# A change to a kernel

A Trainium2 kernel in Tile. Each change is traced through the code before it is run; then its result is given, and at the end why.

## The inputs

From the reference program:

~~~python
D_MODEL = 1024
BATCH = 1
SEQ = 256
DEPTH = 2
N_MIXERS = 2
HEAD_DIM = 128
GDN_HEADS = D_MODEL // HEAD_DIM
GDN_CONV = 4
GDN_CHUNK = 64
NSA_Q_HEADS = D_MODEL // HEAD_DIM
NSA_KV_HEADS = NSA_Q_HEADS // 4
CMP_LEN = 32
CMP_STRIDE = 16
SLC_BLOCK = 64
SLC_TOPK = 16
WINDOW = 512
NSA_Q_BLOCK = 64
MEM_TOKENS = 256
MEM_HEADS = 4
NUM_BUCKETS = 32
MAX_DISTANCE = 128
D_FF = ((8 * D_MODEL // 3 + 255) // 256) * 256
FFN_CONV = 3
MEM_WIDTH = MEM_HEADS * HEAD_DIM
MIX_WIDTH = D_MODEL + MEM_WIDTH
GDN_COLS = 4 * GDN_HEADS * HEAD_DIM + 2 * GDN_HEADS
NSA_KV_WIDTH = NSA_KV_HEADS * HEAD_DIM
NSA_COLS = NSA_Q_HEADS * HEAD_DIM + 6 * NSA_KV_WIDTH + 3 * NSA_Q_HEADS
N_GDN = (DEPTH + 1) // 2
N_NSA = DEPTH // 2
EPS = 1e-6
GRID_W = 64
CTX_LEN = 256
HEAD_DIM_2 = 64
ATTN_WIDTH = D_MODEL // 2
N_Q_HEADS = ATTN_WIDTH // HEAD_DIM_2
N_KV_HEADS = 2
Q_GROUP = N_Q_HEADS // N_KV_HEADS
KV_WIDTH = N_KV_HEADS * HEAD_DIM_2
ATTN_SCALE = HEAD_DIM_2 ** -0.5
Q_BLOCK = 128
N_MOD = 9
def setup_inputs(seed=0):
    out = dict(first_inputs(seed))
    for name, value in second_inputs(seed + 1).items():
        if name != "x":
            out[name + "_2"] = value
    return out
def setup_inputs(seed=0):
    import zlib
    import numpy as np
    out = dict(_drawn_inputs(seed))
    spreads = {}
    factors = {'norm_mix_w': 3.047,
     'norm_ffn_w': 2.767,
     'mem_norm_w': 8.0,
     'gdn_norm_w': 4.857,
     'nsa_cmp_pos_k': 8.0,
     'nsa_cmp_pos_v': 10.825,
     'ffn_conv_b': 4.04,
     'ctx_2': 5.216,
     'b_mod_2': 3.765,
     'qk_norm_g_2': 8.0,
     'pool_scale_2': 5.241,
     'v_norm_g_2': 5.536,
     'b_sp_2': 5.444,
     'rel_bias': 2.908}
    for name, (base, spread) in spreads.items():
        noise = np.random.default_rng([zlib.crc32(name.encode()), seed]).standard_normal(out[name].shape)
        drawn = base * np.exp(spread * noise) if base else spread * noise
        out[name] = __import__('jax').numpy.asarray(drawn.astype(out[name].dtype))
    for name, factor in factors.items():
        out[name] = (out[name] * factor).astype(out[name].dtype)
    return out
~~~

## The kernel

This version passes the check below. Parts that the changes do not touch are left out, as marked.

~~~python
# ... lines 1 to 5 stand in the diff
from concourse import mybir
from concourse._compat import with_exitstack
F32 = mybir.dt.float32
F32R = mybir.dt.float32r
BF16 = mybir.dt.bfloat16
AF = mybir.ActivationFunctionType
OP = mybir.AluOpType
AX = mybir.AxisListType
P = 128
D = 1024
S = 256
KD = D // P
DFF = 2816
NFC = DFF // 256
# ... lines 20 to 23 left out
def shape_constants():
# ... lines 25 to 38 left out
    cc = np.stack([co, co], 2).reshape(S, 64)
# ... lines 40 to 43 left out
    for g, w in enumerate((2, 4, 8, 16)):
        lo, hi = np.clip(t - w // 2, 0, S), np.clip(t + w // 2, 0, S)
# ... lines 46 to 57 left out
def bc(ap, dim, n):
    return ap.unsqueeze(dim).to_broadcast([*ap.shape[:dim], n, *ap.shape[dim:]])
def view(ap, shape):
    names = "abcd"[:len(shape)]
    return ap.rearrange(f"p ({' '.join(names)}) -> p {' '.join(names)}", **dict(zip(names[1:], shape[1:])))
# ... lines 63 to 70 left out
def play(gens):
    for g in gens:
        next(g, None)
def pipeline(items, first, second, ahead):
    done = []
# ... lines 76 to 80 left out
class Cols:
    def __init__(self, hi, lo):
        self.hi, self.lo = hi, lo
        self.rest = []
    def finish(self):
        while self.rest:
            self.rest.pop(0)()
# ... lines 88 to 93 left out
        self.load, self.w = load, None
# ... lines 95 to 98 left out
class Net:
    def __init__(self, ctx, tc, a, out):
        self.ctx, self.tc, self.nc, self.a, self.out = ctx, tc, tc.nc, a, out
        pool = lambda name, **k: ctx.enter_context(tc.tile_pool(name=name, **k))
        self.cst = pool("cst", bufs=1)
        self.wp = pool("wp", bufs=3)
        self.pg = pool("pg", bufs=20)
        self.scp = pool("scp", bufs=8)
        self.sm = pool("sm", bufs=4)
        self.mp = pool("mp", bufs=2)
        self.ps = pool("ps", bufs=8, space=bass.MemoryType.PSUM)
        self.dr = pool("dr", bufs=1, space=bass.MemoryType.DRAM)
        self.n = 0
        self.fill = None
        self.hold = None
    def page(self, name, shape=(1024,), dt=F32):
        self.n += 1
        t = self.pg.tile([P, 1024], dt, tag="pg", name=f"{name}{self.n}")
        n = int(np.prod(shape))
        return t[:, :n] if len(shape) == 1 else view(t[:, :n], shape)
    def sc(self, dt=F32):
        self.n += 1
        return self.scp.tile([P, 512], dt, tag="sc", name=f"sc{self.n}")
    def small(self, tag, n, bufs=None):
        self.n += 1
        return self.sm.tile([P, n], F32, tag=tag, name=f"{tag}{self.n}", bufs=bufs)
    def bank(self, tag="ps"):
        self.n += 1
        return self.ps.tile([P, 512], F32, tag=tag, bufs=7 if tag == "ps" else 1, name=f"{tag}{self.n}")
    def cols(self, name):
        mk = lambda s: [self.page(name + s, (4, S), F32R) for _ in range(2)]
        return Cols(mk("h"), mk("l"))
    def first_constants(self):
        nc = self.nc
        self.c3 = self.cst.tile([P, 384], F32, name="c3")
        nc.sync.dma_start(self.c3[:, 0:128], self.a["cst"][:, 0:128])
# ... lines 135 to 140 stand in the diff
        nc.vector.memset(self.phalf, 0.5)
        self.vec = self.cst.tile([P, 512], F32, name="vec")
        self.vcol = {}
        self.vectors([("norm_mix_w", 16)], 3 * P + 88)
    def vectors(self, group, c0):
# ... lines 146 to 148 left out
        for name, n in group:
            if name[-1] in "01" and name.startswith("ffn_conv"):
                src = a[name[:-1]][int(name[-1])]
            else:
                src = a[name]
            nc.sync.dma_start(t[r:r + n], src.flatten().rearrange("(r c) -> r c", c=P))
            self.vcol[name] = c0 + r
            r += n
        ps = self.bank()
        self.tr(ps[:, :r], t[:r], self.ident[:r, :r])
        nc.vector.tensor_copy(self.vec[:, c0:c0 + r], ps[:, :r])
    def constants(self):
        nc = self.nc
        nc.sync.dma_start(self.c3[:, 128:384], self.a["cst"][:, 128:384])
        self.eye4 = self.cst.tile([P, 32], F32, name="eye4")
        nc.vector.tensor_reduce(self.eye4, self.ident.rearrange("p (j b) -> p b j", j=4), axis=AX.X, op=OP.add)
        self.ones = self.cst.tile([P, 4], F32, name="ones")
        nc.vector.memset(self.ones, 1.0)
        for i, group in enumerate([
# ... lines 168 to 180 left out
    def w(self, src, shape, pages=False):
        self.n += 1
        kk, n = shape
# ... lines 184 to 189 left out
        if pages:
            hi, lo = ([self.page("w", (1024,), F32R) for _ in range(2)] for _ in range(2))
        else:
            hi, lo = (self.wp.tile([P, 2048], F32R, tag=f"w{x}", name=f"w{x}{self.n}")[:, :kk * n] for x in "hl")
            hi, lo = ([x[:, i * kk * n // 2:(i + 1) * kk * n // 2] for i in range(2)] for x in (hi, lo))
# ... lines 195 to 202 left out
        hi, lo = ([y for x in xs for y in ([x[:, k * n:(k + 1) * n] for k in range(kk // 2)])] for xs in (hi, lo))
# ... lines 204 to 206 left out
    def split(self, hi, lo, src):
        self.nc.scalar.activation(hi, src, AF.Copy)
        self.nc.vector.tensor_tensor(lo, src, hi.bitcast(F32), op=OP.subtract)
    def held(self):
        return nullcontext() if self.hold is None else self.tc.issue_after(self.hold)
    def mm(self, *a, **k):
        self.last = self.nc.tensor.matmul(*a, **k).ins
    def tr(self, *a, **k):
        self.last = self.nc.tensor.transpose(*a, **k).ins
    def step(self, n=1):
        if self.fill is not None:
            with self.tc.issue_after(self.last):
                for _ in range(n):
                    next(self.fill, None)
    def steps(self):
# ... lines 222 to 225 left out
        mm = self.mm
        mm(out, l[0], r[0], start=start, stop=False)
        mm(out, l[0], r[1], start=False, stop=False)
        mm(out, l[1], r[0], start=False, stop=stop)
# ... lines 230 to 250 left out
    def norm_t(self, x, t, outs, ss=None, later=False):
# ... lines 252 to 278 left out
        ps = self.bank()
# ... lines 280 to 283 left out
    def wcols(self, src, c0, n, pages=False):
# ... lines 285 to 303 left out
        for _ in self.feature_steps(*args):
            pass
    def w512(self, src, c0, pages=False):
        return [self.w(src[q * 512:(q + 1) * 512, c0:c0 + 512].rearrange("(k p) c -> p k c", p=P), [4, 512], pages)
                for q in range(2)]
    def token_steps(self, src, c0, h, consume, w=None, halves=False):
        w = self.w512(src, c0) if w is None else w
        for t in range(2):
            ps = self.bank()
            for k in range(KD):
                self.mm3(ps, h.k(k, slice(t * P, (t + 1) * P)), w[k // 4][k % 4], k == 0, k == KD - 1)
                if halves and k == 3:
                    yield
            consume(t, ps)
            yield
    def token_rows(self, *args):
        for _ in self.token_steps(*args):
            pass
    def tail_rows(self, src, c0, n, h):
        nc = self.nc
        hw = (n + 512) // 2
        banks = [[self.bank() for _ in range(2)] for _ in range(2)]
        for q in range(4):
            w = self.w(src[q * 256:(q + 1) * 256, c0:c0 + 2 * hw].rearrange("(k p) c -> p k c", p=P), [2, 2 * hw])
# ... lines 328 to 334 left out
        qm = self.page("qm", (4, S))
# ... lines 336 to 340 left out
            tp = self.transpose4([row[:, i * P:(i + 1) * P] for i in range(4)])
            nc.scalar.activation(qm[:, :, t * P:(t + 1) * P], view(tp, (4, P)), AF.Copy)
        return small, qm
# ... lines 344 to 350 stand in the diff
            h = hs[s][t]
            for k in range(2):
                cs = slice(c * 512, (c + 1) * 512)
                self.mm3(acc[s, t][c], (h[0][:, k], h[1][:, k]), self.wk(w, k, cs),
                         i == 0 and k == 0, i == nk - 1 and k == 1)
        def run(i, w, hs, t):
            for s in range(streams):
                if i == 0:
                    acc[s, t] = [self.bank("fill" if s and t and c else "ps") for c in range(2)]
                for c in range(2):
                    half(i, w, hs, t, s, c)
                    yield
        for i in range(nk):
# ... lines 364 to 370 stand in the diff
            if 0 < i < nk - 2:
                yield from run(*pend.pop(0), 1)
            if ahead is not None and i == nk - 3:
                ahead.start()
        done(0, 0, acc[0, 0])
        for s in range(streams):
            for c in range(2):
                for p in pend:
                    half(*p, 1, s, c)
                    yield
            if s == 0:
                done(0, 1, acc[0, 1])
        self.late = [lambda s=s, t=t: done(s, t, acc[s, t]) for s in range(1, streams) for t in range(2)]
    def rows2(self, i, wsrc):
# ... lines 385 to 394 stand in the diff
            vb = [self.bank() for _ in range(2)]
            for t in range(2):
                ps = self.bank()
                for g in range(2):
                    self.xs(w[g], hs[0], t, ps[:, g * S:(g + 1) * S])
                if not t:
                    self.step()
                    hs[0].finish()
                    self.step()
# ... lines 404 to 407 left out
                def turn(t=t, row=row):
                    for g in range(2):
                        for f in range(2):
                            self.tr(vb[g][:, f * S + t * P:f * S + (t + 1) * P],
                                    row[:, (2 * g + f) * P:(2 * g + f + 1) * P], self.ident)
# ... lines 413 to 419 stand in the diff
            gates, vals, w = [None] * n, [None] * n, [None] * 2
            order = [(half, s) for half in range(2) for s in reversed(range(n))]
            if g == 0:
                order.sort(key=lambda x: -x[1])
            for half, s in order:
                if half and g in early:
                    vals[0] = early[g]
                    continue
                if w[half] is None:
                    w[half] = self.wcols(w_up, half * DFF + g * 256, 256)
                ps = self.bank()
                for f in range(2):
# ... lines 432 to 437 stand in the diff
                y = gates[s] = self.sc()
                if conv is None:
                    nc.scalar.activation(y, ps, AF.Silu)
                    continue
                cw, cb = conv
                for f in range(2):
# ... lines 444 to 446 left out
                    for j in (1, 0):
                        d = 2 - j
                        nc.vector.scalar_tensor_tensor(y_[:, d:], p_[:, :S - d], tap(j), y_[:, d:],
# ... lines 450 to 462 stand in the diff
        for t in range(2):
            m = self.page("m")
            self.nc.sync.dma_start(m, self.a["mem"][0, t * P:(t + 1) * P])
            self.norm_t(m, t, [(self.v("mem_norm_w", layer * 8, 8), None, h)], None, True)
        return h
    def mem_kv(self, layer, h):
        nc = self.nc
        km, vm = self.page("km", (4, S)), self.page("vm", (2, 512))
        src = self.a["mem_w_kv"][layer]
        keys = self.feature_steps(src, 0, 512, h,
                                  lambda f0, ps: nc.scalar.activation(km[:, f0:f0 + 2], view(ps, (2, S)), AF.Copy))
        def steps():
            yield from keys
            yield from self.token_steps(src, 512, h, lambda t, ps: nc.scalar.activation(vm[:, t], ps, AF.Copy))
        return (km, vm), steps()
    def mem_attend(self, qm, kv):
        nc = self.nc
        km, vm = kv
        out = [self.page("mo", (2, 4, P), F32R) for _ in range(2)]
        def unit(t, hp):
# ... lines 483 to 487 left out
            yield
# ... lines 489 to 491 left out
            yield
# ... lines 493 to 499 left out
    def softmax(self, s):
        nc = self.nc
        _, a, n = s.shape
# ... lines 503 to 511 left out
    def gdn(self, h, first):
        nc, a = self.nc, self.a
        mm = self.mm
        tt, ts, stt = nc.vector.tensor_tensor, nc.vector.tensor_scalar, nc.vector.scalar_tensor_tensor
        src = a["gdn_w_in"][0]
        G = 4
# ... lines 518 to 530 left out
        hv, beta, x, e, zz, q2, g, gc, egc, negc, kd, c, nk, aq = (gs[:, i * 16:(i + 1) * 16] for i in range(14))
# ... lines 532 to 560 left out
        def conv_steps(j, nm):
            dst = [self.page(nm, (8, P)) for _ in range(2)]
            def conv(f0, ps):
# ... lines 564 to 577 left out
        def unit(n, hg):
            heads = range(hg * G, hg * G + G)
            hs = slice(hg * G, hg * G + G)
# ... lines 581 to 615 left out
        def levels():
            two = [self.mp.tile([P, 2048], F32, tag="mraw", name=f"lev{i}") for i in range(2)]
# ... lines 618 to 694 left out
            yield
# ... lines 696 to 703 left out
        play([ks] * 4)
        hm = self.mem_norm(0)
        play([ks] * 4)
        decays()
        qT, qs = conv_steps(0, "q")
        play([qs] * 3)
        hm.rest.pop(0)()
        play([qs] * 3)
        hm.finish()
        play([qs] * 2)
        u00, u01, u10, u11 = (unit(*u) for u in units)
        kvm, kv = self.mem_kv(0, hm)
        play([kv, kv, u00, kv, kv, u00, u10, kv, u10, u01, kv, u01])
# ... lines 717 to 720 left out
        play([vs, u11, m0, vs, u11, m1, vs, lv, m0, u00, vs, lv, m1, u10, m0, vs, lv, m2, m1, vs, lv, m3, m2, vs,
              lv, m3, u01, vs, lv, m2, u11, m3, z1, lv, u00, u10, z1, lv, u01, u11, lv, z1, lv, lv, z1, lv, lv])
        flat = lambda x: x.rearrange("p a b -> p (a b)")
        KD_, NKV, U = flat(kT[0]), [flat(x) for x in vT], LT
        state, os_ = {}, {}
# ... lines 726 to 732 stand in the diff
                    for i, p_, s_ in zip(heads, four(ps), four(state[hg])):
                        mm(p_, kT[n][:, i], s_, start=True, stop=True)
                    for i, p_, r_ in zip(heads, four(ps), four(grp(NKV[n], hg))):
                        stt(r_, p_, negc[:, n * 8 + i:n * 8 + i + 1], r_, op0=OP.mult, op1=OP.add)
                yield
            for hg, heads in hgs:
                py = self.bank()
                for p_, l_, r_ in zip(four(py), four(grp(U[n], hg)), four(grp(NKV[n], hg))):
                    mm(p_, l_, r_, start=True, stop=True)
                y = ys[hg] = self.sc()
                nc.scalar.activation(y, py, AF.Copy)
            yield
            for hg, heads in hgs:
                if not n:
# ... lines 747 to 754 stand in the diff
                if n:
                    ps = self.bank()
                    for i, p_, s_ in zip(heads, four(ps), four(state[hg])):
                        mm(p_, qT[n][:, i], s_, start=True, stop=True)
                    tt(blk(o), blk(ps), bc(egc[:, n * 8 + hg * G:n * 8 + hg * G + G], 2, P), op=OP.mult)
                po = self.bank()
                for p_, l_, r_ in zip(four(po), four(grp(AT[n], hg)), four(ys[hg])):
                    mm(p_, l_, r_, start=True, stop=True)
                if n:
                    tt(o, o, po, op=OP.add)
                else:
                    nc.vector.tensor_copy(o, po)
                yield
        def output(n, hg):
            o = os_[n, hg]
            aqu = aq[:, n * 8 + hg * G:n * 8 + hg * G + G]
# ... lines 771 to 776 left out
            tt(blk(o), blk(o), bc(f, 2, P), op=OP.mult)
            tt(o, o, z[hg][:, n], op=OP.mult)
            yield
            po = self.transpose4(four(o))
            nw = self.v("gdn_norm_w", 0, 1)
            hi, lo = (m[:, hg * G:(hg + 1) * G] for m in mix[n])
            nc.scalar.activation(hi, blk(po), AF.Copy, scale=nw)
            stt(lo, blk(po), nw, hi.bitcast(F32), op0=OP.mult, op1=OP.subtract)
        for _ in chunk(0):
# ... lines 786 to 796 left out
    def nsa_bias(self):
# ... lines 798 to 800 left out
        ps = self.bank()
# ... lines 802 to 805 left out
        self.rows = []
        for i in range(3):
            r = self.page("R")
            src = bass.AP(tensor=scratch.tensor, offset=scratch.offset + i * P, ap=[[1, P], [512, 8], [1, P]])
# ... lines 810 to 819 left out
    def compress(self, kc, pos, w1, w2, feature_major, o):
# ... lines 821 to 829 left out
        ps = self.bank()
        for hf in range(2):
# ... lines 832 to 834 left out
            for l in range(16):
                j = l % 4
                self.mm(ps[32 * j:32 * j + 32, :P], flat[:, hf * 16 + l], raw[:, l],
                                 start=hf == 0 and l < 4, stop=hf == 1 and l >= 12, tile_position=(0, 32 * j))
# ... lines 839 to 842 left out
        yield
        ps = self.bank()
        self.mm(ps[:, :32], part, self.eye4, start=True, stop=True)
        hid = self.sc()[:, :30]
        nc.scalar.activation(hid, ps[:, :30], AF.Silu)
        yield
        ps = self.bank()
        if feature_major:
            self.mm(ps[:, :30], w2t, hid, start=True, stop=True)
            nc.vector.tensor_copy(o, ps[:, :30])
            return
        for g in range(2):
            self.mm(ps[:15, g * P:(g + 1) * P], hid[:, g * 15:(g + 1) * 15], w2t, start=True, stop=True)
        nc.vector.tensor_copy(o, ps[:15, :256])
    def nsa_ahead(self):
        return Ahead(lambda: [self.wcols(self.a["nsa_w_in"][0], c0, 256, True) for c0 in (1792, 2304)])
    def nsa(self, h, first):
        nc, a = self.nc, self.a
        mm = self.mm
        tt, ts = nc.vector.tensor_tensor, nc.vector.tensor_scalar
        src = a["nsa_w_in"][0]
        two = lambda ps: view(ps, (2, S))
# ... lines 865 to 870 stand in the diff
            nc.scalar.activation(vt[:, :, t], view(ps, (2, S)), AF.Copy)
        hm = self.mem_norm(1)
        kcv = self.page("kcv", (2, 2, S))
        self.feature_rows(src, D, 512, h, lambda f0, ps: nc.scalar.activation(kcv[:, f0 // 2], two(ps), AF.Copy))
        cv = self.page("cv")
        kc, vc = cv[:, 0:30], cv[:15, 256:512]
        ck, cv = (self.compress(kcv[:, i], self.v("nsa_cmp_pos_" + x, 0, 32), a["nsa_cmp_w1_" + x][0],
                                a["nsa_cmp_w2_" + x][0], not i, o) for i, (x, o) in enumerate((("k", kc), ("v", vc))))
        kc, vc = view(kc, (2, 15)), view(vc, (2, P))
        ksw = self.page("ksw", (2, 2, S))
        ks, kw = (self.feature_steps(src, c0, 256, h, lambda f0, ps, j=j: nc.scalar.activation(
            ksw[:, :, j], two(ps), AF.Copy)) for c0, j in ((1536, 0), (2048, 1)))
        play([ck, cv, ks])
        hm.finish()
        play([ks, ck, kw, ck, cv, kw, ck, cv, ks, kw])
        kvm, kv = self.mem_kv(1, hm)
        play([kv] * 6 + [cv])
        gates, qm = self.tail_rows(src, 2560, 24, h)
        gates = gates.rearrange("p t c -> p (t c)")
        nc.scalar.activation(gates, gates, AF.Exp, scale=-1.0)
        ts(gates, gates, 1.0, None, op0=OP.add)
        nc.vector.reciprocal(gates, gates)
        gates = view(gates, (2, 8, 3))
        bias = self.bias
        qT = [self.page("q", (4, S)) for _ in range(2)]
        def queries(g):
            return self.feature_steps(src, g * 512, 512, h, lambda f0, ps: nc.scalar.activation(
                qT[g][:, f0:f0 + 2], two(ps), AF.Copy, scale=P ** -0.5))
        mix = [None, None]
        def unit(t, g):
            tok = slice(t * P, (t + 1) * P)
            nk = (t + 1) * P
            hs = slice(4 * g, 4 * g + 4)
# ... lines 904 to 958 left out
            pend, first = (vc[:, g], pt[:15]), True
            po = None
            for j in range(2):
                for k in range(t + 1):
# ... lines 963 to 968 left out
                    pend, first = (vt[:, j, k, g * P:(g + 1) * P], pt), False
# ... lines 970 to 972 left out
        for _ in queries(0):
# ... lines 974 to 980 left out
    def mixed(self, layer, mix, mo, done, ahead, between={}):
        order = (4, 5, 0, 1, 2, 3)
        def lhs(s, i):
            i = order[i]
            if i < 4:
                return [(m[0][:, 2 * i:2 * i + 2], m[1][:, 2 * i:2 * i + 2]) for m in mix]
            j = 2 * i - 8
            return [(m[:, 0, j:j + 2], m[:, 1, j:j + 2]) for m in mo]
        self.down(6, lambda i: self.rows2(order[i], self.a["w_out"][layer]), lhs, done, 1, ahead, between)
    def residual(self, rows, then, gates=None, scale=1.0):
        nc = self.nc
        def done(s, t, banks):
            ss = self.small("ss", 2)
            for c in range(2):
                cs = slice(c * 512, (c + 1) * 512)
                x = rows[s][t][:, cs]
                if gates is None:
                    nc.vector.tensor_tensor(x, x, banks[c], op=OP.add)
                else:
                    tmp = self.sc()
                    nc.vector.tensor_tensor(tmp, banks[c], gates[s][:, cs], op=OP.mult)
                    nc.vector.scalar_tensor_tensor(x, tmp, scale, x, op0=OP.mult, op1=OP.add)
                nc.scalar.activation(self.sc(BF16), x, AF.Square, scale=1.0 / 32, accum_out=ss[:, c:c + 1])
            then(s, t, ss)
        return done
    def norm_after(self, x, mods, gates=None, scale=1.0):
        out = []
        def then(s, t, ss):
            if not out:
                out.append(self.cols("h"))
            self.norm_t(x[t], t, [(*mods(), out[0])], ss, t == 1)
        return out, self.residual([x], then, gates, scale)
    def block1(self):
        nc, a = self.nc, self.a
        self.x = [self.cst.tile([P, D], F32, name=f"x{t}") for t in range(2)]
        x = self.x
        load = lambda t: nc.sync.dma_start(x[t], a["x"][0, t * P:(t + 1) * P])
        load(0)
        self.first_constants()
        first = Ahead(lambda: self.w512(a["gdn_w_in"][0], 3 * D))
        first.start()
        load(1)
        h = self.cols("h")
        for t in range(2):
            self.norm_t(x[t], t, [(self.v("norm_mix_w", 0, 8), None, h)], None, t == 1)
# ... lines 1026 to 1032 stand in the diff
        h2, done = norm_to("norm_mix_w", 8)
        n0 = self.nsa_ahead()
        self.ffn(h, a["ffn_w_up"][0], a["ffn_w_down"][0], done, ("ffn_conv_w0", "ffn_conv_b0"), f0, n0,
                 {0: self.nsa_load, 3: self.nsa_bias, **{6 + i: lambda i=i: self.nsa_flip(i) for i in range(3)}})
# ... lines 1037 to 1045 stand in the diff
            r = self.row_rstd(ss)
            nc.vector.scalar_tensor_tensor(x[t], x[t], r, fin, op0=OP.mult, op1=OP.mult)
            if not out:
# ... lines 1049 to 1057 stand in the diff
        cv = self.cc.rearrange("p k (r j) -> p k r j", j=2)
        for j, n in enumerate(("c_2", "c_ctx_2")):
# ... lines 1060 to 1069 stand in the diff
            self.n += 1
            kk = 4 // nb
            raws.append(view(self.mp.tile([P, 2048], F32, tag="mraw", name=f"mraw{self.n}"), (kk, nb * 512)))
# ... lines 1073 to 1079 stand in the diff
            if k0 == 0:
                ps = self.bank("fill")
            kk = 4 // nb
            for k in range(kk):
# ... lines 1084 to 1122 stand in the diff
    def gate(self, layer, j, c=0):
        return self.bcast(self.modd[layer][c, j * D:(j + 1) * D], self.page("gate"))
    def gates2(self):
        g = self.mp.tile([P, 2 * D], F32, tag="mraw", name="gates2")
        return [self.bcast(self.modd[0][c, 2 * D:3 * D], g[:, c * D:(c + 1) * D]) for c in range(2)]
    def mixer_a(self, hs, first, out):
        h = hs[0]
        nc, a = self.nc, self.a
        mm = self.mm
        tt, ts = nc.vector.tensor_tensor, nc.vector.tensor_scalar
        src = a["w_in_a_2"][0]
        cst = self.page("ropeg")
        nc.sync.dma_start(cst[:, :256], a["cst"][:, C_ROPE:C_ROPE + 256])
        qg = a["qk_norm_g_2"][0]
        nc.sync.dma_start(cst[:, 256:384], bass.AP(tensor=qg.tensor, offset=qg.offset, ap=[[0, P], [1, 128]]))
        gq = view(cst[:, 256:384], (2, 64))
        pw = cst[:, 384:896]
        nc.sync.dma_start(view(pw, (4, P)), a["pool_w_2"][0].rearrange("g p c -> p g c"))
        pl = self.page("pl", (2, 512))
        kv = self.page("kv")
        kT, vt = kv[:, :512], view(kv[:, 512:], (4, P))
        qT = self.page("qT", (4, S))
        tk, q2s = self.page("tab"), self.page("q2", (2, 512))
        tab, kr = view(tk[:, :512], (2, 2, 2, 64)), view(tk[:, 512:], (2, 2, P))
        for j in range(2):
            c4 = view(cst[:, :256], (2, 2, 64))
            tt(tab[:, :, j, 0], c4[:, :, 0], bc(gq[:, j], 1, 2), op=OP.mult)
# ... lines 1150 to 1184 left out
        def keys(s, t, ps):
# ... lines 1186 to 1190 left out
            else:
                tt(view(k, (2, 64)), x, bc(gq[:, 1], 1, 2), op=OP.mult)
# ... lines 1193 to 1196 left out
        def rows(w, t):
            ps = self.bank()
            for k in range(KD):
                self.mm3(ps, h.k(k, slice(t * P, (t + 1) * P)), w[k // 4][k % 4], k == 0, k == KD - 1)
            return ps
        wq = first.start()
        wkv = self.wcols(src, 512, 256)
        wp = self.w512(src, 768)
        pool_in = lambda t: nc.scalar.activation(pl[:, t], rows(wp, t), AF.Copy)
        qb, kb = rows(wq, 0), keys_in(1, 0)
        h.finish()
# ... lines 1208 to 1212 left out
        qb = rows(wq, 1)
        avg = [self.page("avg", (4, S)) for _ in range(2)]
        for k in range(2):
            nc.sync.dma_start(avg[k], view(a["cst"][:, C_POOL + k * 1024:C_POOL + (k + 1) * 1024], (4, S)))
        hs[1].rest.pop(0)()
# ... lines 1218 to 1224 stand in the diff
            ps = self.bank()
            for k in range(2):
                mm(ps[:, :S], pl[:, k, g * P:(g + 1) * P], avg[k][:, g], start=k == 0, stop=k == 1)
            m = self.sc()
            hold.append(nc.scalar.activation(m[:, :S], ps[:, :S], AF.Copy).ins)
            return m
        def pool_out(g, m):
# ... lines 1232 to 1234 left out
            for t in range(2):
                hi, lo, p_ = mix[t][0][:, 4 + g], mix[t][1][:, 4 + g], ps[:, t * P:(t + 1) * P]
                nc.scalar.activation(hi, p_, AF.Copy, scale=sc)
                nc.vector.scalar_tensor_tensor(lo, p_, sc, hi.bitcast(F32), op0=OP.mult, op1=OP.subtract)
        kb0 = keys_in(0, 0)
        self.step()
        ms = [pooled(0), pooled(1)]
        hs[1].finish()
        ms.append(pooled(2))
        pool_out(0, ms[0])
        kb1 = keys_in(0, 1)
        ms.append(pooled(3))
# ... lines 1247 to 1250 left out
        d = out(mix)
        ks.append(keys(1, 1, kb))
# ... lines 1253 to 1259 left out
        self.step()
        put_keys(0, kc)
        def attend(t, i):
            ps = [self.bank() for _ in range(2)]
# ... lines 1264 to 1266 left out
            yield
            pts = []
            for p in ps:
                tp = self.transpose4([p[:, k * P:(k + 1) * P] for k in range(4)])
                pts.append(self.sc())
                nc.scalar.activation(pts[-1], tp, AF.Copy)
            yield
# ... lines 1274 to 1278 left out
            self.split(mix[t][0][:, i], mix[t][1][:, i], po[:, :P])
        A, B, C, E, F, G, H, I = (attend(t, i) for t in range(2) for i in range(4))
        play([A, d, B, d, A, C, d, B, A, E, d, C, B, F, E, C, G, E])
        play([F, d, G, d, F, H, d, G, F, I, d, H, G, I, H, I])
        for _ in d:
            pass
    def mixer_c(self, h, first):
        nc, a = self.nc, self.a
        mm = self.mm
        src = a["w_in_c_2"][0]
# ... lines 1289 to 1296 stand in the diff
            nc.vector.tensor_scalar(v[t], v[t], r, None, op0=OP.mult)
        def mul(f0, ps):
            u = self.sc()
# ... lines 1300 to 1306 left out
            for f in range(2):
                pv = lambda x: view(x, (2, 2, P))[:, :, f]
                nc.vector.scalar_tensor_tensor(pv(m), pv(ps), self.v("v_norm_g_2", f0 + f, 1),
                                               bc(bsp[:, (f0 + f) * P:(f0 + f + 1) * P], 1, 2),
                                               op0=OP.mult, op1=OP.add)
            for t in range(2):
                mt = view(m, (2, 2, P))[:, t]
                nc.vector.tensor_tensor(mt, mt, view(u, (2, 2, P))[:, :, t], op=OP.mult)
                self.split(mix[t][0][:, f0:f0 + 2], mix[t][1][:, f0:f0 + 2], mt)
        self.feature_rows(src, 0, D, h, mul)
        return mix
    def mixer_c_load(self):
        self.wsp = self.page("ws", (8, P))
        self.nc.sync.dma_start(self.wsp, self.a["w_sp_2"][0].rearrange("g p q -> p g q"))
        self.bsp = self.bcast(self.a["b_sp_2"][0].flatten(), self.page("bsp"))
    def mixer_c_consts(self):
        nc, ws = self.nc, self.wsp
        self.wsT = self.page("wsT", (8, P))
        for g in range(2):
# ... lines 1326 to 1331 stand in the diff
            self.nc.sync.dma_start(self.ctxt[t], self.a["ctx_2"][0, t * P:(t + 1) * P])
    def ctx_rows(self, t):
        if t == 0:
            self.hc = self.cols("hc")
        self.norm_t(self.ctxt[t], t, [(*self.mods(0, 0, 1), self.hc)], None, True)
# ... lines 1337 to 1344 stand in the diff
                outs.append(self.cols("h"))
            self.norm_t(rows[s][t], t, [(*self.mods(0, 1, s), outs[s])], ss, s == 1 or t == 1)
# ... lines 1347 to 1354 stand in the diff
            i = (i + 2) % 4
            if i < 2:
                return [wo[(4 * j + 2 * i) * 64:(4 * j + 2 * i + 2) * 64].rearrange("(k p) c -> p k c", p=64)
                        for j in range(2)]
            return self.rows2(i, wo)
        up, dn = a["ffn_w13_2"], a["ffn_w2_2"]
        f01, f10, f11 = (self.ffn_ahead(w) for w in (up[0, 1], up[1, 0], up[1, 1]))
        mc = Ahead(lambda: self.w512(a["w_in_c_2"][0], D, True))
        h, done = norm_to((0, 5), 1.0, (0, 2))
        self.mixer_a(outs, ma, lambda mix: self.down_steps(4, wsrc, lambda s, i: lhs(mix, (i + 2) % 4), done, 1, f01))
        h2, done = norm_to((0, 8), 0.5, (1, 0))
# ... lines 1366 to 1373 stand in the diff
        def store(s, t, ss):
            for c in range(2):
                cs = slice(c * 512, (c + 1) * 512)
                nc.sync.dma_start(self.out[0, t * P:(t + 1) * P, cs], x[t][:, cs])
        self.ffn(h, up[1, 1], dn[1, 1], self.residual([x], store, [self.gate(1, 8)], 0.5), None, f11)
_INS = ['x', 'mem', 'rel_bias', 'norm_mix_w', 'norm_ffn_w', 'final_norm_w', 'mem_norm_w', 'mem_w_kv', 'w_out',
        'gdn_w_in', 'gdn_conv_w', 'gdn_a_log', 'gdn_dt_bias', 'gdn_norm_w', 'nsa_w_in', 'nsa_cmp_pos_k',
        'nsa_cmp_w1_k', 'nsa_cmp_w2_k', 'nsa_cmp_pos_v', 'nsa_cmp_w1_v', 'nsa_cmp_w2_v', 'ffn_w_up', 'ffn_conv_w',
        'ffn_conv_b', 'ffn_w_down', 'c_2', 'ctx_2', 'c_ctx_2', 'w_mod_2', 'b_mod_2', 'norm_g_2', 'ffn_w13_2',
        'ffn_w2_2', 'w_in_a_2', 'qk_norm_g_2', 'pool_w_2', 'pool_scale_2', 'w_out_a_2', 'w_in_c_2', 'v_norm_g_2',
        'w_sp_2', 'b_sp_2', 'w_out_c_2']
@with_exitstack
def network(ctx, tc, a, out):
    net = Net(ctx, tc, a, out)
# ... lines 1388 to 1393 left out
def build(arrays):
    import concourse.bacc as _bacc
# ... lines 1396 to 1399 left out
    out = nc.dram_tensor("out_0_dram", (1, S, D), F32, kind="ExternalOutput").ap()
# ... lines 1401 to 1403 left out
def kernel(**inputs):
    from concourse.bass_utils import run_bass_kernel_spmd as _run
# ... lines 1406 to 1409 left out
~~~

## The check

Each version is built for the chip and then run in the instruction-level simulator with its race detector on. The run must end, and the outputs must be finite and agree with the reference within bounds. A version can fail by a data race, a semaphore race, a deadlock, NaN or inf, wrong values, a read of memory that it has not written, or a refusal by the build. The simulator fills memory that was never written with NaN and refuses most reads of bytes that still belong to an earlier tile. Tile gives a tile its slot at its first write; tiles of one tag take their slots in the order in which the code first writes them, while other ready work may be reordered; a deadlock over slots is found when the kernel is built.

## Change 1, to the kernel above

~~~diff
--- before.py
+++ after.py
@@ -1,5 +1,6 @@
 import math
 from contextlib import ExitStack, nullcontext
+from itertools import chain
 import numpy as np
 import concourse.bass as bass
 import concourse.tile as tile
@@ -135,6 +136,9 @@
         self.ident = self.c3[:, 0:128]
         self.triu = self.c3[:, 128:256]
         self.flip = self.c3[:, 256:384]
+        self.pick = self.cst.tile([P, 4], F32, name="pick")
+        nc.vector.memset(self.pick, 0.0)
+        nc.vector.memset(self.pick[:, 1::2], 1.0)
         self.mhalf = self.cst.tile([P, 16], F32, name="mhalf")
         nc.vector.memset(self.mhalf, -0.5)
         self.phalf = self.cst.tile([P, 4], F32, name="phalf")
@@ -344,7 +348,7 @@
     def down(self, *args, **kwargs):
         for _ in self.down_steps(*args, **kwargs):
             pass
-    def down_steps(self, nk, wsrc, lhs, done, streams=1, ahead=None, between={}):
+    def down_steps(self, nk, wsrc, lhs, done, streams=1, ahead=None, between={}, steps=()):
         acc = {}
         pend = []
         def half(i, w, hs, t, s, c):
@@ -364,7 +368,8 @@
             w = self.w(wsrc(i), [2, D], i == nk - 1)
             hs = [lhs(s, i) for s in range(streams)]
             yield from run(i, w, hs, 0)
-            self.step()
+            if i in steps:
+                self.step()
             pend.append((i, w, hs))
             if i in between:
                 between[i]()
@@ -385,10 +390,11 @@
         return wsrc[i * 256:(i + 1) * 256].rearrange("(k p) c -> p k c", p=P)
     def ffn_ahead(self, w_up):
         return Ahead(lambda: [self.wcols(w_up, DFF + g * 256, 256, True) for g in range(2)])
-    def ffn(self, hs, w_up, w_down, done, conv=None, first=None, ahead=None, between={}):
+    def ffn(self, hs, w_up, w_down, done, conv=None, first=None, ahead=None, between={}, middle=None, steps=0):
         nc = self.nc
         n = len(hs)
-        hid = [[self.page("hid") for _ in range(6)] for _ in range(n)]
+        pages = [self.page("hid") for _ in range((n * NFC + 1) // 2)]
+        hid = [[pages[(s * NFC + g) // 2][:, (s * NFC + g) % 2 * 512:][:, :512] for g in range(NFC)] for s in range(n)]
         early, turns = {}, []
         if n == 1:
             w = first.start()
@@ -413,7 +419,8 @@
                 turns.append(turn)
             early = {0: vb[0], 1: vb[1]}
         for g in range(NFC):
-            self.step()
+            if g < steps:
+                self.step()
             if g in between:
                 with self.tc.issue_after(self.last):
                     between[g]()
@@ -432,6 +439,8 @@
                     self.ws(w[half], hs[s], f, ps[:, f * S:(f + 1) * S])
                     if turns:
                         turns.pop(0)()
+                    if n > 1:
+                        self.step()
                 if half:
                     vals[s] = ps
                     continue
@@ -450,13 +459,14 @@
                                                        op0=OP.mult, op1=OP.add)
                 nc.scalar.activation(y, y, AF.Silu)
             for s in range(n):
-                nc.vector.tensor_tensor(hid[s][g // 2][:, (g % 2) * 512:(g % 2 + 1) * 512], vals[s], gates[s],
-                                        op=OP.mult)
+                nc.vector.tensor_tensor(hid[s][g], vals[s], gates[s], op=OP.mult)
         def lhs(s, i):
             hi, lo = self.sc(F32R), self.sc(F32R)
-            self.split(hi, lo, hid[s][i // 2][:, (i % 2) * 512:(i % 2 + 1) * 512])
+            self.split(hi, lo, hid[s][i])
             hi, lo = view(hi, (2, S)), view(lo, (2, S))
             return [(hi[:, :, t * P:(t + 1) * P], lo[:, :, t * P:(t + 1) * P]) for t in range(2)]
+        if middle is not None:
+            middle()
         self.down(NFC, lambda i: self.rows2(i, w_down), lhs, done, n, ahead)
     def mem_norm(self, layer):
         h = self.cols("mem")
@@ -726,7 +736,7 @@
         mix = [[self.page("mix", (8, P), F32R) for _ in range(2)] for _ in range(2)]
         hgs = [(hg, range(hg * G, hg * G + G)) for hg in range(2)]
         def chunk(n):
-            ys = {}
+            ys, st = {}, None
             if n:
                 for hg, heads in hgs:
                     ps = self.bank()
@@ -747,8 +757,9 @@
                     ps = self.bank()
                     for p_, l_, r_ in zip(four(ps), four(grp(KD_, hg)), four(ys[hg])):
                         mm(p_, l_, r_, start=True, stop=True)
-                    self.n += 1
-                    state[hg] = self.scp.tile([P, 512], F32, tag="st", name=f"st{hg}", bufs=2)
+                    if not hg:
+                        st = self.page("st", (2, 512))
+                    state[hg] = st[:, hg]
                     nc.scalar.activation(state[hg], ps, AF.Copy)
             for hg, heads in hgs:
                 o = os_[n, hg] = self.sc()
@@ -865,6 +876,10 @@
         vt = self.page("v", (2, 2, 256))
         w = first.start()
         for t in range(2):
+            if t:
+                self.step()
+                h.finish()
+                self.step()
             ps = self.bank()
             for j in range(2):
                 self.xs(w[j], h, t, ps[:, j * S:(j + 1) * S])
@@ -1026,7 +1041,7 @@
         def norm_to(name, o):
             return self.norm_after(x, lambda: (self.v(name, o, 8), None))
         mix, mo, rest = self.gdn(h, first)
-        self.fill = self.mod_rows(0)
+        self.fill = self.mod_rows(0, range(1))
         f0, f1 = (self.ffn_ahead(a["ffn_w_up"][i]) for i in range(2))
         h, done = norm_to("norm_ffn_w", 0)
         self.mixed(0, mix, mo, done, f0, rest)
@@ -1037,9 +1052,6 @@
         mix, mo, rest = self.nsa(h2[0], n0)
         h, done = norm_to("norm_ffn_w", 8)
         self.mixed(1, mix, mo, done, f1, rest)
-        self.step(14)
-        self.fill = None
-        self.ctx_load()
         fin = self.bcast(a["final_norm_w"], self.page("fin"))
         out = []
         def final(s, t, ss):
@@ -1049,9 +1061,10 @@
                 out.append(self.cols("h"))
             self.norm_t(x[t], t, [(*self.mods(0, 0, 0), out[0])], None, t == 1)
         self.ffn(h, a["ffn_w_up"][1], a["ffn_w_down"][1], self.residual([x], final), ("ffn_conv_w1", "ffn_conv_b1"), f1, None,
-                 {2: lambda: self.ctx_rows(0), 4: lambda: self.hc.finish(), 5: lambda: self.ctx_rows(1),
+                 {0: self.ctx_load, 2: lambda: self.ctx_rows(0), 4: lambda: self.hc.finish(), 5: lambda: self.ctx_rows(1),
                   7: lambda: self.hc.finish()})
         self.h = out[0]
+        self.fill = chain(self.mod_sums(0, range(2, 9)), self.mod_sums(1, range(6)))
     def mod_init(self):
         nc = self.nc
         self.cc = self.cst.tile([P, KD, 32], F32, name="cc")
@@ -1060,10 +1073,10 @@
             nc.scalar.activation(cv[:, :, :, j], bc(self.v(n, 0, 8), 2, 16), AF.Silu)
         self.modd = [self.dr.tile([2, 9 * D], F32, name=f"mod{i}") for i in range(2)]
         self.modc = [self.cst.tile([P, 2 - i, 72], F32, name=f"modc{i}") for i in range(2)]
-    def mod_rows(self, layer):
+    def mod_rows(self, layer, groups):
         nc, a = self.nc, self.a
-        w, bm = a["w_mod_2"][layer], a["b_mod_2"][layer]
-        blocks = [(g, 4 if g < 4 else 2, k0) for g in range(5) for k0 in range(0, KD, 1 if g < 4 else 2)]
+        w = a["w_mod_2"][layer]
+        blocks = [(g, 4 if g < 4 else 2, k0) for g in groups for k0 in range(0, KD, 1 if g < 4 else 2)]
         raws = []
         def load():
             g, nb, k0 = blocks[len(raws)]
@@ -1073,7 +1086,6 @@
             nc.sync.dma_start(raws[-1], w[k0 * P:(k0 + kk) * P, g * 2048:g * 2048 + nb * 512].rearrange(
                 "(k p) c -> p k c", p=P))
         load()
-        pend = None
         for n, (g, nb, k0) in enumerate(blocks):
             if n + 1 < len(blocks):
                 load()
@@ -1084,39 +1096,71 @@
                 for j in range(nb):
                     self.mm(ps[32 * j:32 * j + 32], self.cc[:, k0 + k], raws[n][:, k, j * 512:(j + 1) * 512],
                             start=k0 + k == 0, stop=k0 + k == KD - 1, tile_position=(0, 32 * j))
-            if k0 + kk < KD:
+            if k0 + kk == KD:
+                yield from self.mod_out(layer, ps, range(2 * g, 2 * g + nb // 2), 512)
+            else:
                 yield
+    def mod_sums(self, layer, js):
+        nc = self.nc
+        w = self.a["w_mod_2"][layer]
+        blocks = [(j, k0) for j in js for k0 in range(0, KD, 2)]
+        raws = []
+        def load():
+            j, k0 = blocks[len(raws)]
+            self.n += 1
+            raws.append(view(self.mp.tile([P, 2048], F32, tag="mraw", name=f"mraw{self.n}"), (2, D)))
+            nc.sync.dma_start(raws[-1], w[k0 * P:(k0 + 2) * P, j * D:(j + 1) * D].rearrange("(k p) c -> p k c", p=P))
+        load()
+        for n, (j, k0) in enumerate(blocks):
+            if n + 1 < len(blocks):
+                load()
+            if k0 == 0:
+                self.n += 1
+                sums = [self.page("sum")]
+                if layer == 0 and j < 5:
+                    sums.append(self.mp.tile([P, D], F32, tag="sum", bufs=1, name=f"sum{self.n}"))
+            for k in range(2):
+                for i, x in enumerate(sums):
+                    c = self.cc[:, k0 + k, i:i + 1]
+                    if k0 + k == 0:
+                        nc.vector.tensor_scalar(x, raws[n][:, k], c, None, op0=OP.mult)
+                    else:
+                        nc.vector.scalar_tensor_tensor(x, raws[n][:, k], c, x, op0=OP.mult, op1=OP.add)
+            yield
+            if k0 + 2 < KD:
                 continue
-            np_ = 32 * nb
-            self.n += 1
-            m = self.mp.tile([P, 512], F32, tag="mb", name=f"mb{self.n}")
-            nc.sync.dma_start(m[:np_], bass.AP(tensor=bm.tensor, offset=bm.offset + g * 2048,
-                                               ap=[[512, nb], [0, 32], [1, 512]]))
-            nc.vector.tensor_tensor(m[:np_], ps[:np_], m[:np_], op=OP.add)
-            for j in range(nb):
-                if 2 * g + j // 2 in (2, 5, 8):
-                    c0 = g * 2048 + j * 512
-                    nc.sync.dma_start(self.modd[layer][:, c0:c0 + 512], m[32 * j:32 * j + 2])
-            yield
-            if pend is not None:
-                self.mod_cols(layer, *pend)
-                yield
-            pend = g, nb, m
-        self.mod_cols(layer, *pend)
-    def mod_cols(self, layer, g, nb, m):
+            ps = self.bank("fill")
+            for i, x in enumerate(sums):
+                for b in range(4):
+                    self.mm(ps[32 * b:32 * b + 32, :256], bc(self.pick[:, 1 - i:3 - i], 1, 16),
+                            x[:, b * 256:(b + 1) * 256], start=i == 0, stop=i == len(sums) - 1,
+                            tile_position=(0, 32 * b))
+            yield from self.mod_out(layer, ps, (j,), 256)
+    def mod_out(self, layer, ps, js, n):
         nc = self.nc
-        np_ = 32 * nb
+        bm = self.a["b_mod_2"][layer]
+        nb = len(js) * D // n
+        np_, ni, c0 = 32 * nb, n // P, js[0] * D
+        self.n += 1
+        m = self.mp.tile([P, 512], F32, tag="mb", name=f"mb{self.n}")[:np_, :n]
+        nc.sync.dma_start(m, bass.AP(tensor=bm.tensor, offset=bm.offset + c0, ap=[[n, nb], [0, 32], [1, n]]))
+        nc.vector.tensor_tensor(m, ps[:np_, :n], m, op=OP.add)
+        for b in range(nb):
+            if (c0 + b * n) // D % 3 == 2:
+                nc.sync.dma_start(self.modd[layer][:, c0 + b * n:c0 + (b + 1) * n], m[32 * b:32 * b + 2])
+        yield
         ps = self.bank("fill")
-        for i in range(4):
-            self.tr(ps[:, i * P:i * P + np_], m[:np_, i * P:(i + 1) * P], self.ident[:np_, :np_])
+        for i in range(ni):
+            self.tr(ps[:, i * P:i * P + np_], m[:, i * P:(i + 1) * P], self.ident[:np_, :np_])
         for c in range(2 - layer):
-            o = self.modc[layer][:, c, 16 * g:16 * g + 4 * nb].rearrange("p (j i) -> p i j", i=4)
-            nc.vector.tensor_copy(o, view(ps, (4, 4, 32))[:, :, :nb, c])
-            for j in range(2 * g, min(2 * g + 2, 9)):
+            o = self.modc[layer][:, c, c0 // P:c0 // P + nb * ni].rearrange("p (b i) -> p i b", i=ni)
+            nc.vector.tensor_copy(o, view(ps[:, :ni * P], (ni, 4, 32))[:, :, :nb, c])
+            for j in js:
                 if j % 3 == 1:
                     s = self.modc[layer][:, c, 8 * j:8 * j + 8]
                     nc.vector.scalar_tensor_tensor(s, s, 1.0, self.v("norm_g_2", layer * 24 + (j // 3) * 8, 8),
                                                    op0=OP.add, op1=OP.mult)
+        yield
     def mods(self, layer, j, c=0):
         o = self.modc[layer][:, c]
         return o[:, (3 * j + 1) * 8:(3 * j + 2) * 8], o[:, 3 * j * 8:(3 * j + 1) * 8]
@@ -1218,7 +1262,7 @@
         q2.append(queries(1, qb))
         kb = keys_in(1, 1)
         pool_in(1)
-        self.fill = self.mod_rows(1)
+        self.fill = self.mod_rows(1, range(3, 5))
         mix = [[self.page("mix", (8, P), F32R) for _ in range(2)] for _ in range(2)]
         hold = []
         def pooled(g):
@@ -1289,8 +1333,14 @@
         mix = [[self.page("mix", (8, P), F32R) for _ in range(2)] for _ in range(2)]
         v = [self.page("v") for _ in range(2)]
         for c in range(2):
-            self.token_rows(src, D + c * 512, h, lambda t, ps: nc.scalar.activation(
+            rows = self.token_steps(src, D + c * 512, h, lambda t, ps: nc.scalar.activation(
                 v[t][:, c * 512:(c + 1) * 512], ps, AF.Gelu_apprx_tanh), None if c else first.start())
+            next(rows)
+            if not c:
+                self.step()
+                h.finish()
+                self.step()
+            play([rows])
         wsT, bsp = self.wsT, self.bsp
         for t in range(2):
             r = self.row_rstd(self.sumsq(v[t]))
@@ -1326,6 +1376,7 @@
             tp = self.transpose4([ws[:, 4 * g + i] for i in range(4)])
             nc.scalar.activation(self.wsT[:, 4 * g:4 * g + 4], view(tp, (4, P)), AF.Copy)
     def ctx_load(self):
+        self.step(99)
         ctx = self.mp.tile([P, 2 * D], F32, tag="mraw", name="ctx")
         self.ctxt = [ctx[:, t * D:(t + 1) * D] for t in range(2)]
         for t in range(2):
@@ -1337,8 +1388,7 @@
     def block2(self):
         nc, a = self.nc, self.a
         x = self.x
-        ctx, h, hc = self.ctxt, self.h, self.hc
-        rows = (x, ctx)
+        rows, gates = [x], []
         outs = []
         def then0(s, t, ss):
             if len(outs) == s:
@@ -1347,8 +1397,13 @@
         def norm_to(gate, scale, mods):
             return self.norm_after(x, lambda: self.mods(*mods), [self.gate(*gate)], scale)
         ma = Ahead(lambda: self.w512(a["w_in_a_2"][0], 0, True))
-        self.ffn([h, hc], a["ffn_w13_2"][0, 0], a["ffn_w2_2"][0, 0],
-                 self.residual(rows, then0, self.gates2(), 0.5), ahead=ma)
+        def middle():
+            self.step(99)
+            self.ctx_load()
+            rows.append(self.ctxt)
+            gates.extend(self.gates2())
+        self.ffn([self.h, self.hc], a["ffn_w13_2"][0, 0], a["ffn_w2_2"][0, 0],
+                 self.residual(rows, then0, gates, 0.5), None, None, ma, {}, middle)
         wo = a["w_out_a_2"][0]
         lhs = lambda mix, i: [(m[0][:, 2 * i:2 * i + 2], m[1][:, 2 * i:2 * i + 2]) for m in mix]
         def wsrc(i):
@@ -1366,8 +1421,6 @@
         self.ffn(h, up[0, 1], dn[0, 1], done, None, f01, f10)
         h, done = norm_to((1, 2), 0.5, (1, 1))
         self.ffn(h2, up[1, 0], dn[1, 0], done, None, f10, mc, {2: self.mixer_c_load, 5: self.mixer_c_consts})
-        self.step(36)
-        self.fill = None
         mix = self.mixer_c(h[0], mc)
         h, done = norm_to((1, 5), 1.0, (1, 2))
         self.down(4, lambda i: self.rows2(i, a["w_out_c_2"][0]), lambda s, i: lhs(mix, i), done, 1, f11)
~~~

### Trace

1. Hunks in order.
- `chain` is imported. `pick` [P,4] is added in `cst`, with two memsets.
- `down_steps` and `ffn` gain `steps` arguments that gate `self.step()`.
- `hid` becomes (n·11+1)//2 shared pages. With n > 1, a step runs per feature, and `middle()` runs before `down`.
- gdn state moves from tag "st" to one page.
- `nsa` and `mixer_c` gain step / finish / step.
- `mod_rows` takes groups. `mod_sums` is new (tags "mraw", "pg", "sum", bank "fill"). `mod_out` replaces `mod_cols`.
- `ctx_load` drains the fill, and is called at g = 0 of the second ffn and again in `middle`.
- `rows` and `gates` become lists filled late. `self.step(14)` and `self.step(36)` go.

2. Is every modulation column produced once? Layer 0: `mod_rows(0, range(1))` covers columns 0–2047, j = 0, 1; `mod_sums(0, range(2, 9))` covers 2–8. Layer 1: sums cover 0–5; `mod_rows(1, range(3, 5))` covers group 3 (j = 6, 7) and group 4 (nb = 2, j = 8). That is 9 + 9, with no hole and no overlap.

3. Does `pick` select rows correctly? The memsets give 0,1,0,1. For i = 0, `pick[:, 1:3]` is 1,0, repeated 16 times: even output rows sum x, odd rows receive 0. For i = 1, `pick[:, 0:2]` is 0,1: odd rows add the context sum. `cc` has the same parity, from `(r j)` with j = 2. The weight is K = 128, M = 32 from dim 0 of an SBUF tile, written by memsets in `first_constants`. Output quadrant 32b agrees with `tile_position=(0, 32 * b)`.

4. Does `start` of one quadrant destroy another group? The order is i outer, b inner: four starts at quadrants 0, 32, 64, 96, then four accumulations. The Trainium skill's PSUM page limits a first matmul's clearing to the bank and the quadrants it writes, so the open groups are independent. With one sum, start and stop coincide.

5. `mod_out`, by numbers. A sum has n = 256, nb = 4, np_ = 128, ni = 2: two transposes at 0 and 128, and `view(ps[:, :256], (2,4,32))[:, :, :4, c]` is [P,2,4]. The destination has 8 columns, viewed `(b i) -> i b`, which matches. Group 0 has n = 512, nb = 4, ni = 4, 16 columns. Group 4 has nb = 2, np_ = 64: transposes fill 64 columns of each 128, and only `:2` of the four 32-wide parts is read, so no unwritten PSUM is touched. Layer 0, j ≥ 5 reads c = 1 as zero plus bias, finite; context uses only j ≤ 4: j = 0, 1 from `mod_rows`, and j = 2 to 4, where two sums exist.

6. Is the second `sums` tile initialised? At k0 + k = 0 `tensor_scalar` writes it, and later trips accumulate. The scalar is [P,1] in SBUF, and all operands start at partition 0.

7. Pages during block2's first ffn. `hid` has 11, `self.h` 4, `self.hc` 4, one "sum": 20 of 20. Could a second sum wait for ever? It waits for the first sum's `mm` reads, issued earlier in the same generator, and those wait for VectorE sums, the "fill" bank and, through `issue_after` in `step`, the ffn's matmuls traced before them. The bank is freed by `tensor_tensor(m, ps...)` and then by the copies, which depend on no later page. At `i == nk - 3` the ahead needs 8 pages: h and hc have been read by then, leaving 9. No cycle.

8. `hid` indices: s = 0, g = 10 is page 5, half 0; s = 1, g = 0 is page 5, half 1; s = 1, g = 10 is page 10, half 1. Slices do not overlap. For n = 1 there are 6 pages, as before.

9. Does the fill finish before `gates2` and the "fill" accumulator of stream 1? Each j takes 4 + 2 yields; 13 j make 78. The ffn offers 11·2·2·2 = 88 steps, and `middle` runs `self.step(99)`. Then ctx and gates2 take the two "mraw" slots, free by then. `rows` and `gates` are filled before `self.down` calls `done`. Closed by `middle()` standing before `self.down(...)`.

10. Block 1: group 0 needs 7 + 2 = 9 steps. Two are in nsa and two in each ffn; `ctx_load` at g = 0 drains the rest before `ctx_rows(0)` at g = 2 and before `final` uses `mods(0, 0, 0)`. The first ctx tile is re-read from DRAM in `middle`, so losing its slot to `mod_sums` loads is harmless.

11. gdn state: `st[:, hg]` is [P,512]; hg = 0 creates the page, hg = 1 fills its other half, both before chunk 1 reads. The total of live pages there cannot be formed from printed lines. Space: tag "st" gave up 2·2048 bytes and "sum" adds 4096; `pick` adds 16 bytes of data, 32 as padded, small.

12. `mixer_c`: `next(rows)` performs t = 0, and `play([rows])` performs t = 1 up to its yield, after `consume`. The lambda's `c` is used within its own trip. Each token tile is consumed once.

13. With `self.step(36)` gone, does the layer 1 fill finish? Group 3 needs 9 nexts, ending in the columns for `mods(1, 2)`. Group 4 needs 3 more, and its 13th overall writes `modd` for `self.gate(1, 8)`; the 14th finishes its unused-by-gate columns. Printed calls after `self.fill = self.mod_rows(1, range(3, 5))` and before `self.gate(1, 8)`: two in mixer_a, two in each of two ffns, two in mixer_c, eight in all. `steps` stays at its default in every printed call, so down and the ffn group loops add none.

14. Five more are needed before `self.gate(1, 8)`. Lines 1232–1234, 1247–1250, 1253–1259 and the `attend` bodies (eight units) stand left out and may hold them. If they do not, the gate reads DRAM never written. The printed lines do not settle it; an unseen shortage is not asserted.

15. Weighing: indices, PSUM groups, slots and the drains in `ctx_load` and `middle` close. The riskiest new access is the layer 1 gate read through `modd`, whose steps are only partly printed; the riskiest printed one, `gates2`, is closed by `self.step(99)` in `middle`. The forecast is a pass, with a read of unwritten memory as the chief alternative.

Verdict before the run: it passes the check (chance of passing: 64 in 100).

### Result

The version was refused by the build.

~~~text
AssertionError: matmul: the stationary operand (lhsT) lowers to [[4, 128], [0, 16], [1, 2]], which must be a [K, M] pattern with exactly one free dimension (got 3 dims including the partition dim); slice or rearrange lhsT so its free dims merge (the compiler back end: "RHS AP can only have one free dimension")
  line 443, in ffn: self.step()
  line 224, in step: next(self.fill, None)
  line 1135, in mod_sums: self.mm(ps[32 * b:32 * b + 32, :256], bc(self.pick[:, 1 - i:3 - i], 1, 16),
  line 217, in mm: self.last = self.nc.tensor.matmul(*a, **k).ins
~~~

## Trying a fix

The message refuses the stationary operand of the `self.mm` in `mod_sums`. `pick` is [P, 4], so a partition steps 4 elements over 128. `bc(self.pick[:, 1 - i:3 - i], 1, 16)` inserts a step of 0 with count 16 before the slice's step of 1 with count 2: `[[4, 128], [0, 16], [1, 2]]`. Sixteen repeats of a pair cannot merge into one free dimension, though they amount to 32 columns. Step 3 of the trace checked the values and M = 32, not the number of dimensions. The change set this off with `pick` and this call. A repair can store the alternation over 32 columns at both starts. Starts 1 and 0 need columns 0 to 32; 34 columns keep whole pairs. The printed `mod_rows` call takes one 32-wide row of `cc` and has no such slip.

~~~diff
--- before.py
+++ after.py
@@ -137,5 +137,5 @@
         self.triu = self.c3[:, 128:256]
         self.flip = self.c3[:, 256:384]
-        self.pick = self.cst.tile([P, 4], F32, name="pick")
+        self.pick = self.cst.tile([P, 34], F32, name="pick")
         nc.vector.memset(self.pick, 0.0)
         nc.vector.memset(self.pick[:, 1::2], 1.0)
@@ -1133,5 +1133,5 @@
             for i, x in enumerate(sums):
                 for b in range(4):
-                    self.mm(ps[32 * b:32 * b + 32, :256], bc(self.pick[:, 1 - i:3 - i], 1, 16),
+                    self.mm(ps[32 * b:32 * b + 32, :256], self.pick[:, 1 - i:33 - i],
                             x[:, b * 256:(b + 1) * 256], start=i == 0, stop=i == len(sums) - 1,
                             tile_position=(0, 32 * b))
~~~

`pick[:, 1:33]` is 1, 0 repeated and `pick[:, 0:32]` is 0, 1 repeated, each one free dimension of step 1, and the first memset covers all 34 columns, the second the odd ones among them. The constant grows from 16 to 136 bytes a partition, a small space risk. The refusal hid everything later: the 20 pages during the two-stream ffn, and the 13 steps that layer 1 needs before `self.gate(1, 8)`, of which eight are printed. Those lower the odds, but a pass remains likelier. Chance of passing: 67 in 100.

The patched version produced NaN or inf.

~~~text
NonfiniteError: mod1_294 has 131072 nan elements, 100%
~~~

### A second try, on top of the first

The first try held: the refusal is gone, and a fault that it hid now shows. `mod1_294` is the DRAM tile `mod1`, `self.modd[1]`; 131072 is 128 · 1024, one `bcast` into a gate page, all of it NaN. The layer 1 sums, j = 0 to 5, are finished by the time `middle` has run, so `gate(1, 8)` is left. Steps 13 and 14 of the trace named the shortage: the thirteenth `next` of `mod_rows(1, range(3, 5))` writes j = 8, and eight printed calls precede the gate. The left-out lines evidently do not supply the other five. The change removed `self.step(36)` and made `ffn` step only for g < `steps`, yet no printed call passes `steps`. Passing `steps=NFC` to the first one-stream ffn of block2 uses the new argument and restores no drain.

~~~diff
--- before.py
+++ after.py
@@ -1419,5 +1419,5 @@
         self.mixer_a(outs, ma, lambda mix: self.down_steps(4, wsrc, lambda s, i: lhs(mix, (i + 2) % 4), done, 1, f01))
         h2, done = norm_to((0, 8), 0.5, (1, 0))
-        self.ffn(h, up[0, 1], dn[0, 1], done, None, f01, f10)
+        self.ffn(h, up[0, 1], dn[0, 1], done, None, f01, f10, steps=NFC)
         h, done = norm_to((1, 2), 0.5, (1, 1))
         self.ffn(h2, up[1, 0], dn[1, 0], done, None, f10, mc, {2: self.mixer_c_load, 5: self.mixer_c_consts})
~~~

Two printed steps in `mixer_a`, two inside this ffn and eleven from its group loop make 15, against 14 for the whole generator. The columns for `mods(1, 2)` and the rows for `gate(1, 8)` are then written before either is read. `mod_rows` takes no page, and a one-stream `down` leaves the "fill" bank alone, so no slot cycle is added. Wrong values from the new sums remain the chief risk. Chance of passing: 82 in 100.

The patched version passed the check.

The pass confirms both cures for the check: a single-dimension weight, and rows of `modd` written before `self.gate(1, 8)` reads them. It was not run on a chip. That the left-out lines lack five steps was inferred from the NaN run. `steps=NFC` gives up the step-free group loop in one ffn. The margin still rests on counted calls: 19 printed against 14; a drain before the gate would not.

## Why change 1 failed

The deciding rule comes from the build's message: a matmul's stationary operand may have only one free dimension, and a step of 0 followed by a step of 1 does not merge. Before the change `mod_sums` did not exist, and `mod_rows` fed plain slices of `self.cc`.

The second fault has another rule: a generator's writes enter the program only when its `next` is called, so Tile can order a read only after the writes traced before it. Before the change `self.step(36)` and the unconditional steps of `ffn` and `down_steps` drained the fill before the gate was built.

On a chip. The build refuses this version, so no program exists and nothing reaches a chip.

The trace in hindsight. Step 3 went wrong. It wrote "The weight is K = 128, M = 32 from dim 0 of an SBUF tile" and closed on values, quadrant and writer, without writing out the access pattern. The printed `bc` and the `[P, 4]` tile give it directly.

Steps 13 and 14 counted rightly and named the second fault as possible, an unwritten read at `self.gate(1, 8)`; they left it open because lines were missing. The NaN run bore it out. Step 15 then weighed a pass above it, although the change had removed `self.step(36)` and no printed call passed `steps`.

To carry over. When a change passes a broadcast or rearranged view as a matmul's stationary operand, write out its [step, count] list and check that the free dimensions merge into one. When a change removes a drain, count the remaining calls of the generator up to each read of what it writes.
